# A change to a kernel

A Trainium2 kernel in raw Bass. Each change is traced through the code before it is run; then its result is given, and at the end why.

## The inputs

From the reference program:

~~~python
D_MODEL = 1024
BATCH = 1
SEQ = 512
DEPTH = 1
DEC_BATCH = 8
DEC_SEQ = 1
PAST_LEN = 1024
PAGE_SIZE = 128
ATTN_WIDTH = D_MODEL // 2
MLSTM_WIDTH = D_MODEL - ATTN_WIDTH
A_HEAD_DIM = 64
A_HEADS = ATTN_WIDTH // A_HEAD_DIM
M_HEADS = 4
M_HEAD_DIM = MLSTM_WIDTH // M_HEADS
MOBA_BLOCK = 256
MOBA_TOPK = 3
Q_CHUNK = 64
MLSTM_CHUNK = 64
D_FF = 4 * D_MODEL
RMS_EPS = 1e-6
NEG_INF = float('-inf')
OFF_QA = 0
OFF_KA = ATTN_WIDTH
OFF_VA = 2 * ATTN_WIDTH
OFF_QM = 3 * ATTN_WIDTH
OFF_KM = OFF_QM + MLSTM_WIDTH
OFF_VM = OFF_QM + 2 * MLSTM_WIDTH
OFF_OM = OFF_QM + 3 * MLSTM_WIDTH
OFF_G = OFF_QM + 4 * MLSTM_WIDTH
IN_WIDTH = OFF_G + 2 * M_HEADS
kernel_name = 'hymba_moba_mlstm_step'
_drawn_inputs = setup_inputs
def setup_inputs(seed: int = 0) -> dict:
    key = jax.random.key(seed)
    ks = jax.random.split(key, 20)
    f32 = jnp.float32
    n_pages = PAST_LEN // PAGE_SIZE
    n_phys = (DEC_BATCH * n_pages * 5) // 4
    nrm = jax.random.normal
    x_prompt = nrm(ks[0], (BATCH, SEQ, D_MODEL), f32)
    x_sample = nrm(ks[1], (DEC_BATCH, DEC_SEQ, D_MODEL), f32)
    cache_k = nrm(ks[2], (DEPTH, n_phys, PAGE_SIZE, A_HEADS, A_HEAD_DIM), f32)
    cache_v = nrm(ks[3], (DEPTH, n_phys, PAGE_SIZE, A_HEADS, A_HEAD_DIM), f32)
    page_table = jax.random.permutation(ks[4], n_phys)[:DEC_BATCH * n_pages].reshape(DEC_BATCH, n_pages).astype(jnp.int32)
    state_C = 2.0 * nrm(ks[5], (DEPTH, DEC_BATCH, M_HEADS, M_HEAD_DIM, M_HEAD_DIM), f32)
    state_n = 2.0 * nrm(ks[6], (DEPTH, DEC_BATCH, M_HEADS, M_HEAD_DIM), f32)
    state_m = nrm(ks[7], (DEPTH, DEC_BATCH, M_HEADS), f32)
    ln1_w = 1.0 + 0.05 * nrm(ks[8], (DEPTH, D_MODEL), f32)
    w_in = nrm(ks[9], (DEPTH, D_MODEL, IN_WIDTH), f32) * D_MODEL ** -0.5
    b_i = 0.1 * nrm(ks[10], (DEPTH, M_HEADS), f32)
    b_f = 3.0 + 0.5 * nrm(ks[11], (DEPTH, M_HEADS), f32)
    b_gates = jnp.concatenate([b_i, b_f], axis=-1)
    mlstm_norm_w = 1.0 + 0.05 * nrm(ks[12], (DEPTH, MLSTM_WIDTH), f32)
    w_out = nrm(ks[13], (DEPTH, ATTN_WIDTH + MLSTM_WIDTH, D_MODEL), f32) * D_MODEL ** -0.5
    ln2_w = 1.0 + 0.05 * nrm(ks[14], (DEPTH, D_MODEL), f32)
    w_up = nrm(ks[15], (DEPTH, D_MODEL, D_FF), f32) * D_MODEL ** -0.5
    w_down = nrm(ks[16], (DEPTH, D_FF, D_MODEL), f32) * D_FF ** -0.5
    lnf_w = 1.0 + 0.05 * nrm(ks[17], (D_MODEL,), f32)
    return {'x_prompt': x_prompt, 'x_sample': x_sample, 'cache_k': cache_k, 'cache_v': cache_v,
            'page_table': page_table, 'state_C': state_C, 'state_n': state_n, 'state_m': state_m,
            'ln1_w': ln1_w, 'w_in': w_in, 'b_gates': b_gates, 'mlstm_norm_w': mlstm_norm_w,
            'w_out': w_out, 'ln2_w': ln2_w, 'w_up': w_up, 'w_down': w_down, 'lnf_w': lnf_w}
def setup_inputs(seed=0):
    import zlib
    import numpy as np
    out = dict(_drawn_inputs(seed))
    spreads = {}
    factors = {'mlstm_norm_w': 2.926}
    for name, (base, spread) in spreads.items():
        noise = np.random.default_rng([zlib.crc32(name.encode()), seed]).standard_normal(out[name].shape)
        drawn = base * np.exp(spread * noise) if base else spread * noise
        out[name] = __import__('jax').numpy.asarray(drawn.astype(out[name].dtype))
    for name, factor in factors.items():
        out[name] = (out[name] * factor).astype(out[name].dtype)
    return out
~~~

## The kernel

This version passes the check below. Parts that the changes do not touch are left out, as marked.

~~~python
from contextlib import ExitStack
import numpy as np
import concourse.bass as bass
from concourse import mybir
ALU = mybir.AluOpType
ACT = mybir.ActivationFunctionType
AX = mybir.AxisListType
F32 = mybir.dt.float32
F32R = mybir.dt.float32r
I32 = mybir.dt.int32
P = 128
D = 1024
KT = D // P
SEQ = 512
NT = SEQ // P
NS = 8
TOK = SEQ + NS
HALF = TOK // 2
AH, AD = 8, 64
MH, MD = 4, 128
PAGES, PAGE = 8, 128
AW = AH * AD
EPS = 1e-6
MASKED = -1e30
ASCALE = AD ** -0.5
MSCALE = MD ** -0.5
QA, KA, VA, QM, KM, VM, OM = (4 * i for i in range(7))
GATE_COL = 28 * P
IN_ORDER = [c + t for c in (QA, QM, KM, VM, KA, VA, OM) for t in range(4)]
N_IN, N_OUT = 28, 8
G_OUT = N_IN
G_MLP = N_IN + N_OUT
QUARTERS = 4
# ... lines 34 to 39 stand in the diff
def z_ready(c):
    return made_at(IN_ORDER.index(c))
def plan():
    tasks = [[] for _ in range(G_MLP)]
    def at(g, *names):
        tasks[g] += names
    at(1, ("rows",))
# ... lines 47 to 60 stand in the diff
    at(18, ("sm_r", 3), ("sm_c", 4), ("tok", KM, 2), ("tok", KM, 3), ("sm_c", 5), ("sm_r", 4), ("ml_a", 0))
# ... lines 62 to 65 left out
    at(23, ("gate",), ("ml_t", 3), ("ml_mc", 0), ("ml_mc", 1))
# ... lines 67 to 92 stand in the diff
        jobs[key] = len(jobs)
# ... lines 94 to 97 left out
    job("gates", 1)
# ... lines 99 to 110 stand in the diff
    return tasks, jobs
TASKS, JOBS = plan()
def build(nc, x_prompt, x_sample, cache_k, cache_v, page_table, state_C, state_n, state_m, ln1_w, w_in,
# ... lines 114 to 117 left out
    with ctx:
        ctx.enter_context(nc.allow_non_contiguous_dma(reason="a few hundred elements of gates and states"))
        end = [BASE]
        def place(name, shape, dt=F32, at=None):
            size = 4
            for n in shape[1:]:
                size *= n
            off = end[0] if at is None else at
            t = nc.alloc_sbuf_tensor_at(name, shape, dt, offset=off)
            if at is None:
                end[0] = off + (size + 31) // 32 * 32
            return t, off
        raw, _ = place("raw", [P, 2, KT, 2 * P])
        w_hi, _ = place("w_hi", [P, WSLOTS, KT, P], F32R)
        w_lo, _ = place("w_lo", [P, WSLOTS, KT, P], F32R)
        act_hi, _ = place("act_hi", [P, KT, TOK], F32R)
        act_lo, _ = place("act_lo", [P, KT, TOK], F32R)
        zT, z_at = place("zT", [P, N_IN, TOK])
        h_hi, _ = place("h_hi", [P, KT, TOK], F32R, at=z_at)
        h_lo, _ = place("h_lo", [P, KT, TOK], F32R, at=z_at + 4 * KT * TOK)
        tail_at = z_at + 4 * 2 * KT * TOK
# ... lines 139 to 145 stand in the diff
        om_at = z_at + 4 * OM * TOK
        qs_tok, _ = place("qs_tok", [NS, AW], at=om_at)
        vs_tok, _ = place("vs_tok", [NS, AW], at=om_at + 4 * AW)
        k_stage, _ = place("k_stage", [P, 2, AW], at=om_at + 8 * AW)
        xT, x_at = place("xT", [P, KT, TOK])
        rows, _ = place("rows", [4, 6, TOK], at=x_at)
        att = 1280
        mA, _ = place("mA", [P, 2, att], at=x_at)
        m_h, _ = place("m_h", [P, NT, MD], at=x_at + 8 * att)
        m_kw, _ = place("m_kw", [P, NT, MD], at=x_at + 8 * att + 2048)
        sm_at = x_at + 8 * att + 4096
        sm_b, _ = place("sm_b", [P, MH, 3, NS], at=sm_at)
        sm_kw, _ = place("sm_kw", [P, MH, NS], at=sm_at + 384)
        sm_n, _ = place("sm_n", [P, NS, MH], at=sm_at + 512)
        sm_q, _ = place("sm_q", [P, NS, MH], at=sm_at + 640)
        sm_h, _ = place("sm_h", [P, NS, MH], at=sm_at + 768)
        sm_t, _ = place("sm_t", [P, NS, MH], at=sm_at + 896)
        n_rows, _ = place("n_rows", [NS * MH, MD], at=sm_at + 1024)
        n_new_rows, _ = place("n_new_rows", [NS * MH, MD], at=sm_at + 1536)
        pr, _ = place("pr", [P, 2, att], at=x_at)
        pT, _ = place("pT", [P, att], at=x_at + 8 * att)
        kv, kv_at = place("kv", [P, PAGES, AW])
        x_tok, _ = place("x_tok", [P, NT, D], at=kv_at)
        x_tok2, _ = place("x_tok2", [P, NT, D], at=kv_at)
# ... lines 170 to 176 stand in the diff
        t_at = prod_at + 4096
        gate, _ = place("gate", [P, NS, 4, AH], at=t_at)
        gate_min, _ = place("gate_min", [P, NS, AH], at=t_at + 1024)
        taken, _ = place("taken", [P, NS, AH], at=t_at + 1280)
        page_max, _ = place("page_max", [P, NS, AH], at=t_at + 1536)
        own, _ = place("own", [P, NS, AH], at=t_at + 1792)
# ... lines 183 to 202 stand in the diff
        ones, _ = place("ones", [P, 1])
        even, _ = place("even", [P, 2])
        par, _ = place("par", [P, 20])
        ss, _ = place("ss", [P, 8])
        rs, _ = place("rs", [P, 8])
        power, _ = place("power", [P, 1])
        g_col, _ = place("g_col", [P, 2, NT, MH])
        MS, _ = place("MS", [P, MH])
        w_end, _ = place("w_end", [P, MH, NT])
        m_den, _ = place("m_den", [P, NT])
        m_ss, _ = place("m_ss", [P, NT])
        m_rs, _ = place("m_rs", [P, NT])
        m_s, _ = place("m_s", [4, NS])
        y_ss, _ = place("y_ss", [P, NT + 1, 2])
        y_ms, _ = place("y_ms", [P, NT + 1])
        y_rs, _ = place("y_rs", [P, NT + 1])
        nc_col, _ = place("nc_col", [P, MH])
        rmax, _ = place("rmax", [P, 2, NT])
        nmax, _ = place("nmax", [P, 2, NT])
        rsum, _ = place("rsum", [P, 2, NT])
        rrec, _ = place("rrec", [P, 2, NT])
        bias_i, _ = place("bias_i", [4, 1])
        bias_f, _ = place("bias_f", [P, 1])
        m0_row, _ = place("m0_row", [4, NS])
        s_rows, _ = place("s_rows", [4, 3, NS])
        pt, _ = place("pt", [1, NS * PAGES], I32)
        assert end[0] <= nc.sbuf_usable_end, (end[0], nc.sbuf_usable_end)
        acc = ctx.enter_context(nc.psum_tensor("acc", [P, 4, 512], F32))
        scr = ctx.enter_context(nc.psum_tensor("scr", [P, 4, 512], F32))
        def sem(name):
            return ctx.enter_context(nc.semaphore(name))
# ... lines 234 to 258 left out
        s_ident_ok = sem("ident_ok")
# ... lines 260 to 270 left out
        s_w_hi_ok = sem("w_hi_ok")
        s_w_lo_ok = sem("w_lo_ok")
        s_half_done = sem("half_done")
        s_acc_evac = sem("acc_evac")
# ... lines 275 to 296 left out
        s_ml_hr = sem("ml_hr")
# ... lines 298 to 310 stand in the diff
        s_hs_lo = sem("hs_lo")
# ... lines 312 to 315 left out
        s_out_small = sem("out_small")
# ... lines 317 to 321 left out
        s_pool_chain = sem("pool_chain")
# ... lines 323 to 330 left out
        def bank(*key):
            return scr[:, JOBS[key] % 4, :]
        def open_job(pe, *key):
            n = JOBS[key]
            if n >= 4:
                pe.wait_ge(scr_free[n % 4], n // 4)
            return scr[:, n % 4, :]
        def full(eng, *key):
            eng.wait_ge(s_scr_full, JOBS[key] + 1)
            return bank(*key)
        def free(ins, *key):
            ins.then_inc(scr_free[JOBS[key] % 4], 1)
        def evacuated(eng, *key):
            n = JOBS[key]
            eng.wait_ge(scr_free[n % 4], n // 4 + 1)
        def lookahead(g):
            return g + AHEAD if g + AHEAD < N_MAIN else None
# ... lines 348 to 353 stand in the diff
                sp.dma_start(x_tok[:, i, :], x_prompt[0, i * P:(i + 1) * P, :]).then_inc(x_in[i], 16)
            def unit(r, src, first=True):
                if r >= 2:
                    sp.wait_ge(s_w_lo_ok, 2 * (r - 1))
                sp.dma_start(raw[:, r % 2, :, :], src.rearrange("(k p) n -> p k n", p=P))\
                  .then_inc(raw_in[r % 2], 16)
# ... lines 360 to 372 stand in the diff
            in_unit(1)
            sp.wait_ge(s_pt_in, 16)
# ... lines 375 to 383 left out
            unit(14, w_out[0, :, 0:2 * P])
# ... lines 385 to 394 stand in the diff
            sp.dma_start(lnf_b[:, :], lnf_w.rearrange("(o n) -> o n", o=1).broadcast_to([P, D])
# ... lines 396 to 410 left out
            for i in range(NT + 1):
                evacuated(sp, "yt", i, 0)
                evacuated(sp, "yt", i, 1)
                if i < NT:
                    sp.dma_start(y_prompt[0, i * P:(i + 1) * P, :], y_out[:, i % 2, :]).then_inc(st_y[i % 2], 16)
                else:
                    sp.dma_start(y_sample[:, 0, :], y_out[0:NS, i % 2, :]).then_inc(st_y[i % 2], 16)
            sp.wait_ge(s_y_st0, 48)
# ... lines 419 to 438 stand in the diff
            def to_tok(key, tiles, cols, n):
                out = open_job(pe, *key)
                for t in range(4):
                    mm = pe.transpose(out[0:n, t * P:(t + 1) * P], zT[:, tiles + t, cols], ident[:, :])
# ... lines 443 to 449 stand in the diff
            for j in range(KT):
# ... lines 451 to 473 left out
            def task(name, *a):
# ... lines 475 to 604 left out
                                   page_max[:, :, :].rearrange("p b h -> p (b h)"), start=True, stop=True))
# ... lines 606 to 618 stand in the diff
                    t, lo = h // 2, 64 * (h % 2)
                    for n, parts in enumerate(((0, 1), (2,), (3,))):
                        out = open_job(pe, "att_s", h, n)
                        col = 0
                        for i in parts:
# ... lines 624 to 626 left out
                            col += w
# ... lines 628 to 662 stand in the diff
                    out = open_job(pe, "xt", j, 0)
# ... lines 664 to 666 left out
                elif name == "xt_s":
                    pe.wait_ge(s_x2s_in, 16)
                    out = open_job(pe, "xt_s", 0)
                    for j in range(KT):
# ... lines 671 to 698 stand in the diff
                for t in range(16):
                    g = G_MLP + 16 * i + t
# ... lines 701 to 711 stand in the diff
            pe.wait_ge(s_acc_evac, 2 * N_MAIN)
# ... lines 713 to 720 left out
        def weight_hi(act, g, slot, r_slot, r_round):
            act.wait_ge(raw_in[r_slot], 16 * (r_round + 1))
            if not isinstance(g, int) or g >= WSLOTS:
                act.wait_ge(s_half_done, 2 * (g - WSLOTS + 1))
# ... lines 725 to 734 stand in the diff
            chain = [0]
            def link(ins):
                chain[0] += 1
                ins.then_inc(s_act_chain, 1)
                act.wait_ge(s_act_chain, chain[0])
# ... lines 740 to 775 left out
            def copy_out(dst, src, *key):
                free(act.activation(dst, src, ACT.Copy), *key)
            def task(name, *a):
# ... lines 779 to 880 left out
                elif name == "att_s":
# ... lines 882 to 884 left out
                    for n, parts in enumerate(((0, 1), (2,), (3,))):
# ... lines 886 to 888 left out
                        for i in parts:
                            w = (i + 1) * P
                            ins = act.activation(pr[:, h % 2, P_COL[i]:P_COL[i] + w], out[:, col:col + w], ACT.Exp,
                                                 scale=ASCALE, bias=nmax[:, h % 2, i:i + 1],
                                                 accum_out=rsum[:, h % 2, i:i + 1])
                            col += w
# ... lines 895 to 924 stand in the diff
                    if j == 0:
                        act.wait_ge(s_mix_lo, KT)
                        act.wait_ge(s_out_small, 16 * 5)
                    copy_out(xT[:, j, 0:SEQ], out, "xt", j, 0)
# ... lines 929 to 939 stand in the diff
            for g in range(G_MLP):
# ... lines 941 to 950 stand in the diff
                    if not last or t + AHEAD < 16:
# ... lines 952 to 978 left out
        def _(pool):
            def rsqrt(x, n, free_size):
                return pool.tensor_tensor(x, x, power[0:n, :].to_broadcast([n, free_size]), ALU.pow)
            pool.memset(ident[:, :], 0.0).then_inc(s_pool_chain, 1)
            pool.memset(causal[:, :], 0.0).then_inc(s_pool_chain, 1)
# ... lines 984 to 992 stand in the diff
                               pattern=[[-1, P]], channel_multiplier=1).then_inc(s_causal_ok, 1)
            pool.affine_select(out=even[:, 0:1], in_=even[:, 0:1], compare_op=ALU.is_ge, fill=1.0, base=-64,
                               pattern=[[1, 1]], channel_multiplier=1).then_inc(s_ident_ok, 1)
# ... lines 996 to 1008 left out
            def task(name, *a):
# ... lines 1010 to 1042 left out
                elif name == "ml_o":
# ... lines 1044 to 1055 stand in the diff
                for t in range(16):
# ... lines 1057 to 1072 left out
        def _(dve):
            chain = [0]
            def link(ins):
                chain[0] += 1
                ins.then_inc(s_dve_chain, 1)
                dve.wait_ge(s_dve_chain, chain[0])
# ... lines 1079 to 1107 left out
            def task(name, *a):
# ... lines 1109 to 1289 left out
                    free(dve.tensor_tensor(smax[:, :, :], out, own[:, :, :], ALU.max), "mx_b", 0)
# ... lines 1291 to 1297 left out
                elif name == "zsum":
                    dve.wait_ge(s_samp_exp, 2)
                    out = full(dve, "zsum", 0)[:, 0:NS * AH].rearrange("p (b h) -> p b h", b=NS)
                    free(dve.tensor_tensor(zrec[:, :, :], out, own_p[:, :, :], ALU.add), "zsum", 0)
                    evacuated(dve, "zsum", 0)
                    link(dve.reciprocal(zrec[:, :, :], zrec[:, :, :]))
# ... lines 1304 to 1322 stand in the diff
                        dve.wait_ge(s_causal_ok, 1)
                    for n, parts in enumerate(((0, 1), (2,), (3,))):
# ... lines 1325 to 1337 left out
                        dve.tensor_scalar(nmax[:, h % 2, parts[0]:parts[-1] + 1],
                                          rmax[:, h % 2, parts[0]:parts[-1] + 1], -ASCALE, None, ALU.mult)\
# ... lines 1340 to 1360 stand in the diff
                    dve.wait_ge(s_sm_end, 1)
                    evacuated(dve, "ml_t", h, 0)
                    link(dve.tensor_scalar(zT[:, OM + h, :], zT[:, OM + h, :], 1.0, None, ALU.add))
                    link(dve.reciprocal(zT[:, OM + h, :], zT[:, OM + h, :]))
# ... lines 1365 to 1380 stand in the diff
                    dve.tensor_copy(zT[:, IN_ORDER[g], half * HALF:(half + 1) * HALF],
                                    acc[:, 2 * (g % 2) + half, 0:HALF]).then_inc(s_acc_evac, 1)
            def evac_add(g, side, j, half):
                dve.wait_ge(s_half_done, 2 * g + half + 1)
                x = xT[:, j, half * HALF:(half + 1) * HALF]
                dve.tensor_tensor(x, acc[:, 2 * side + half, 0:HALF], x, ALU.add).then_inc(s_acc_evac, 1)
            for g in range(N_IN):
                if IN_ORDER[g] == VA:
                    for b in range(4):
                        dve.wait_ge(C_out[b], 32)
# ... lines 1391 to 1396 stand in the diff
            for g in range(G_OUT, G_MLP):
# ... lines 1398 to 1400 left out
                for half in range(2):
# ... lines 1402 to 1413 stand in the diff
                    for half in range(2):
                        cols = slice(half * HALF, (half + 1) * HALF)
                        if t < 8:
                            dve.wait_ge(s_half_done, 2 * g + half + 1)
# ... lines 1418 to 1455 left out
    for i, shape in enumerate(_OUTS):
# ... lines 1457 to 1460 left out
~~~

## The check

Each version is built for the chip and then run in the instruction-level simulator with its race detector on. The run must end, and the outputs must be finite and agree with the reference within bounds. A version can fail by a data race, a semaphore race, a deadlock, NaN or inf, wrong values, a read of memory that it has not written, or a refusal by the build. The simulator fills memory that was never written with NaN and refuses most reads of bytes that still belong to an earlier tile.

## Change 1, to the kernel above

~~~diff
--- before.py
+++ after.py
@@ -34,6 +34,8 @@
 N_MAIN = G_MLP + 16 * QUARTERS
 WSLOTS = 4
 AHEAD = 3
+DVE_LO = 22
+MIX_ORDER = (4, 5, 6, 7, 0, 1, 2, 3)
 BASE = 16512
 def made_at(g):
     return 2 * (g + 1)
@@ -47,14 +49,9 @@
     at(2, ("gcols",))
     at(4, ("qs_tok",))
     at(5, ("qb", 0), ("qb", 1))
-    chunk = 0
     for g in range(6, 22):
-        for _ in range(2):
-            b, c = divmod(chunk, 4)
-            at(g, ("score", b, c))
-            if c == 3 and b + 2 < NS:
-                at(g, ("qb", b + 2))
-            chunk += 1
+        if g % 2 == 0 and 8 <= g <= 18:
+            at(g, ("qb", (g - 4) // 2))
     at(16, ("sm_prep",), ("vs_tok",), ("sm_c", 0), ("sm_c", 1), ("tok", VM, 0), ("tok", VM, 1), ("sm_r", 0))
     at(17, ("sm_r", 1), ("sm_c", 2), ("tok", VM, 2), ("tok", VM, 3), ("sm_c", 3), ("sm_r", 2),
        ("tok", KM, 0), ("tok", KM, 1))
@@ -67,26 +64,32 @@
     at(24, ("mx_t",), ("own",), ("ml_mc", 2), ("ml_mc", 3), ("ks_tok",), ("tok", VA, 0), ("tok", VA, 1),
        ("tok", VA, 2), ("tok", VA, 3), ("va_s",), ("om", 0))
     at(25, ("mx_b",), ("att_s", 0), ("om", 1))
-    at(26, ("zsum",), ("att_s", 1), ("att_t", 0), ("att_o", 0), ("pv", 0), ("om", 2))
+    at(26, ("zsum",), ("om", 2))
     at(27, ("om", 3))
-    for h in range(2, AH + 1):
-        if h < AH:
-            at(27, ("att_s", h))
-        at(27, ("att_t", h - 1), ("pv", h - 1), ("att_o", h - 1))
-    at(27, ("pv_end",))
-    for j in range(KT):
-        at(27, ("mix", j))
+    for chunk in range(4 * NS):
+        at(6 + chunk // 2, ("score", chunk // 4, chunk % 4))
+    for h in range(AH):
+        at(27, ("att_d", h))
+        if h + 1 < AH:
+            at(27, ("att_s", h + 1))
+        at(27, ("pv", h), ("att_t", h), ("pv_sum", h))
+        if h >= AH - 2:
+            at(27, ("mix", 2 * (h - AH + 2)), ("mix", 2 * (h - AH + 2) + 1))
+        if h == AH - 1:
+            at(27, ("pv_end",), ("mix", 4), ("mix", 5), ("mix", 6))
+        at(27, ("att_o", h))
+    at(27, ("mix", 7))
     for j in range(KT):
         at(G_OUT + j // 2, ("xt", j))
     at(G_OUT, ("xt_s",))
-    at(33, ("ss", 0), ("ss", 1), ("ss", 2))
-    at(34, ("ss", 3), ("ss", 4), ("ss", 5))
-    at(35, ("ss", 6), ("ss", 7), ("rstd2",))
+    for j in range(KT):
+        at(min(G_OUT + j + 1, G_MLP - 1), ("x2", j))
+    at(G_MLP - 1, ("sumsq",))
     scratch = {
         "gcols": 1, "qs_tok": 1, "qb": 1, "vs_tok": 1, "tok": 1, "sm_prep": 2, "sm_c": 1, "sm_r": 1, "ml_a": 4,
         "ml_o": 2, "ml_t": 1, "ml_mc": 1, "sm_den": 1, "sm_out": 2, "ks_tok": 1, "gate": 1, "mx_t": 1,
-        "own": 1, "va_s": 1, "mx_b": 1, "zsum": 1, "att_s": 3, "att_t": 4, "att_o": 1, "pv": 1, "xt": 1,
-        "xt_s": 1,
+        "own": 1, "va_s": 1, "mx_b": 1, "zsum": 1, "att_s": 3, "att_t": 3, "att_o": 1, "pv": 1,
+        "pv_end": 1, "xt": 1, "xt_s": 1, "sumsq": 1,
     }
     jobs = {}
     def job(*key):
@@ -99,12 +102,10 @@
     for names in tasks:
         for name in names:
             n = scratch.get(name[0], 0)
-            if name[0] == "att_o" and name[1] % 2 == 1:
-                n = 2
-            if name[0] == "ss" and name[1] == 0:
-                n = 2
             for i in range(n):
                 job(*name, i)
+    job("rstd2", 0)
+    job("rstd2", 1)
     for i in range(NT + 1):
         job("yt", i, 0)
         job("yt", i, 1)
@@ -139,7 +140,11 @@
         relu, _ = place("relu", [P, 2, TOK], at=tail_at)
         relu2, _ = place("relu2", [P, 2, TOK], at=tail_at + 4 * 2 * TOK)
         rstd2, _ = place("rstd2", [P, TOK], at=tail_at + 4 * 4 * TOK)
-        x_sq, _ = place("x_sq", [P, 2, TOK], at=tail_at + 4 * 5 * TOK)
+        mix_hi, _ = place("mix_hi", [P, KT, TOK], F32R, at=z_at + 4 * KM * TOK)
+        mix_lo_att, _ = place("mix_lo_att", [P, 4, TOK], F32R, at=z_at + 4 * OM * TOK)
+        mix_lo_ml, _ = place("mix_lo_ml", [P, 4, TOK], F32R, at=z_at + 4 * KA * TOK)
+        x_sq, _ = place("x_sq", [P, 2, TOK], at=z_at + 4 * VA * TOK)
+        sq_sum, _ = place("sq_sum", [P, TOK], at=z_at + 4 * (VA + 2) * TOK)
         y_out, _ = place("y_out", [P, 2, D], at=z_at)
         y_junk, _ = place("y_junk", [P, 512], at=z_at + 4 * 2 * D)
         km_tok, _ = place("km_tok", [P, NT, AW], at=z_at + 4 * VM * TOK)
@@ -170,7 +175,6 @@
         prod, prod_at = place("prod", [P, 2, 2 * AW])
         x_s, _ = place("x_s", [NS, D], at=prod_at)
         x_s2, _ = place("x_s2", [NS, D], at=prod_at)
-        att_tok, _ = place("att_tok", [P, NT, P], at=prod_at)
         C_stage, _ = place("C_stage", [P, MH, MD], at=prod_at + 2048)
         junk, _ = place("junk", [P, D], at=x_at)
         lnf_b, _ = place("lnf_b", [P, D], at=prod_at + 4096)
@@ -183,20 +187,23 @@
         smax, _ = place("smax", [P, NS, AH], at=t_at + 2048)
         own_p, _ = place("own_p", [P, NS, AH], at=t_at + 2304)
         zrec, _ = place("zrec", [P, NS, AH], at=t_at + 2560)
-        pv_s, _ = place("pv_s", [P, NS, AH], at=t_at + 2816)
         own_prod, _ = place("own_prod", [P, 4, NS], at=t_at + 3072)
         mx_col, _ = place("mx_col", [NS * AH, 1], at=t_at + 3200)
         v_tok, _ = place("v_tok", [P, NT, AW])
         vm_tok, vm_at = place("vm_tok", [P, NT, MH, MD + 1])
         wg_hi, _ = place("wg_hi", [P, KT, P], F32R, at=vm_at)
         wg_lo, _ = place("wg_lo", [P, KT, P], F32R, at=vm_at + 4 * D)
+        p_norm, _ = place("p_norm", [P, 2, NT, P], at=vm_at)
+        pv_masked, _ = place("pv_masked", [AH, 2, AW], at=vm_at + 8 * AW)
         cs_at = z_at + 4 * VA * TOK
         Cs, _ = place("Cs", [P, 4, MH, MD], at=cs_at)
         par_rows, _ = place("par_rows", [20, P], at=cs_at)
         wg_raw, _ = place("wg_raw", [P, KT, 8], at=cs_at + 512)
         xn_s, _ = place("xn_s", [P, KT, NS], at=cs_at + 768)
         S, _ = place("S", [P, NS, PAGES, AH])
-        Qb, _ = place("Qb", [P, 2, AW])
+        Qb, qb_at = place("Qb", [P, 2, AW])
+        pv_tok, _ = place("pv_tok", [NS, AW], at=qb_at)
+        pick, _ = place("pick", [AH, 2 * NS - 1])
         M_row, _ = place("M_row", [4, TOK])
         ident, _ = place("ident", [P, P])
         causal, _ = place("causal", [P, P])
@@ -298,13 +305,18 @@
         s_ml_wend = sem("ml_wend")
         s_ml_kw = sem("ml_kw")
         s_att_nmax = sem("att_nmax")
+        s_norm_ok = sem("norm_ok")
+        s_pv_used = sem("pv_used")
+        s_pv_sum = sem("pv_sum")
+        s_pv_tok = sem("pv_tok")
         s_om_exp = sem("om_exp")
         s_gated = sem("gated")
         s_mix_hi = sem("mix_hi")
         s_mix_lo = sem("mix_lo")
         s_x1_sq = sem("x1_sq")
-        s_sq_read = sem("sq_read")
-        s_rstd_ok = sem("rstd_ok")
+        s_sq_added = sem("sq_added")
+        s_rs2_ms = sem("rs2_ms")
+        s_rs2_pow = sem("rs2_pow")
         s_x2_hi = sem("x2_hi")
         s_x2_lo = sem("x2_lo")
         s_hs_hi = sem("hs_hi")
@@ -348,6 +360,11 @@
         block = ctx.enter_context(nc.Block())
         A_COL = [0, 512, 896, 1152]
         P_COL = [0, 128, 384, 768]
+        def tiles(t):
+            return [t[:, k, :] for k in range(t.shape[1])]
+        x_parts = tiles(act_hi), tiles(act_lo)
+        h_parts = tiles(h_hi), tiles(h_lo)
+        mix_parts = tiles(mix_hi), tiles(mix_lo_att) + tiles(mix_lo_ml)
         @block.sync
         def _(sp):
             for i in range(NT):
@@ -360,13 +377,18 @@
             def in_unit(r):
                 c = IN_ORDER[2 * r] * P
                 unit(r, w_in[0, :, c:c + 2 * P])
+            def value_used(b, j):
+                if j < PAGES - 1:
+                    sp.wait_ge(s_pv_used, (PAGES - 1) * b + j + 1)
+                else:
+                    full(sp, "pv", b, 0)
             def pages(cache, b, step):
                 for j in range(PAGES):
                     page = sp.value_load(pt[0:1, b * PAGES + j:b * PAGES + j + 1], min_val=0, max_val=n_phys - 1)
                     if 1 <= step <= NS:
                         sp.wait_ge(s_kmul_ok, 4 * (step - 1) + j // 2 + 1)
                     elif step > NS:
-                        evacuated(sp, "pv", b - 1, 0)
+                        value_used(b - 1, j)
                     src = cache[0, bass.ds(page, 1), :, :, :].rearrange("o p h d -> p (o h d)")
                     sp.dma_start(kv[:, j, :], src).then_inc(kv_in[j], 16)
             in_unit(0)
@@ -385,10 +407,10 @@
             unit(15, w_out[0, :, 2 * P:4 * P])
             for b in range(1, NS):
                 pages(cache_v, b, NS + b)
-            evacuated(sp, "pv", NS - 1, 0)
             for i in range(NT):
+                value_used(NS - 1, 2 * i)
+                value_used(NS - 1, 2 * i + 1)
                 sp.dma_start(x_tok2[:, i, :], x_prompt[0, i * P:(i + 1) * P, :]).then_inc(s_x2_in, 16)
-            evacuated(sp, "att_o", AH - 1, 1)
             sp.wait_ge(s_out_C, 16 * (MH + 1))
             sp.dma_start(x_s2[:, :], x_sample[:, 0, :]).then_inc(s_x2s_in, 16)
             sp.wait_ge(s_pv_end_ok, 2)
@@ -419,20 +441,21 @@
             sp.wait_ge(s_y_st1, 32)
         @block.tensor
         def _(pe):
-            def main(g, slot, side, hi, lo, k_ready=None):
+            def main(g, slot, side, parts, k_ready=None, order=range(KT)):
+                hi, lo = parts
                 pe.wait_ge(s_w_lo_ok, g + 1)
                 for half in range(2):
                     cols = slice(half * HALF, (half + 1) * HALF)
                     if not isinstance(g, int) or g >= 2:
                         pe.wait_ge(s_acc_evac, 2 * (g - 2) + half + 1)
                     out = acc[:, 2 * side + half, 0:HALF]
-                    for k in range(KT):
+                    for n, k in enumerate(order):
                         if half == 0 and k_ready is not None:
-                            k_ready(k)
-                        pe.matmul(out, w_hi[:, slot, k, :], hi[:, k, cols], start=(k == 0), stop=False)
-                        pe.matmul(out, w_hi[:, slot, k, :], lo[:, k, cols], start=False, stop=False)
-                        mm = pe.matmul(out, w_lo[:, slot, k, :], hi[:, k, cols], start=False,
-                                       stop=(k == KT - 1))
+                            k_ready(n)
+                        pe.matmul(out, w_hi[:, slot, k, :], hi[k][:, cols], start=(n == 0), stop=False)
+                        pe.matmul(out, w_hi[:, slot, k, :], lo[k][:, cols], start=False, stop=False)
+                        mm = pe.matmul(out, w_lo[:, slot, k, :], hi[k][:, cols], start=False,
+                                       stop=(n == KT - 1))
                     mm.then_inc(s_half_done, 1)
             def done(mm):
                 mm.then_inc(s_scr_full, 1)
@@ -443,7 +466,7 @@
                 done(mm)
             def every(col, n=P):
                 return col.to_broadcast([n, P])
-            pe.wait_ge(s_ident_ok, 3)
+            pe.wait_ge(s_ident_ok, 4)
             pe.wait_ge(s_par_in, 48)
             out = open_job(pe, "param", 0)
             done(pe.transpose(out[:, 0:20], par_rows[:, :], ident[0:20, 0:20]))
@@ -606,13 +629,27 @@
                 elif name == "pv":
                     b, = a
                     pe.wait_ge(s_samp_exp, 1)
+                    out = open_job(pe, "pv", b, 0)
                     for j in range(PAGES):
                         pe.wait_ge(kv_in[j], 16 * (NS + b + 1))
-                    out = open_job(pe, "pv", b, 0)
+                        mm = pe.matmul(out[0:AH, :], S[:, b, j, :], kv[:, j, :], start=(j == 0),
+                                       stop=(j == PAGES - 1))
+                        if j < PAGES - 1:
+                            mm.then_inc(s_pv_used, 1)
+                    done(mm)
+                elif name == "pv_sum":
+                    b, = a
+                    evacuated(pe, "pv", b, 0)
+                    if b == 0:
+                        pe.wait_ge(s_acc_evac, 2 * (N_IN - 1))
+                    pe.matmul(acc[0:NS, 0, :], pick[:, NS - 1 - b:2 * NS - 1 - b], pv_masked[:, b % 2, :],
+                              start=(b == 0), stop=(b == NS - 1)).then_inc(s_pv_sum, 1)
+                elif name == "pv_end":
+                    pe.wait_ge(s_pv_tok, 1)
+                    out = open_job(pe, "pv_end", 0)
                     for t in range(4):
-                        for j in range(PAGES):
-                            mm = pe.matmul(out[:, 2 * t:2 * t + 2], kv[:, j, t * P:(t + 1) * P],
-                                           S[:, b, j, 2 * t:2 * t + 2], start=(j == 0), stop=(j == PAGES - 1))
+                        mm = pe.transpose(out[:, t * NS:(t + 1) * NS], pv_tok[:, t * P:(t + 1) * P],
+                                          ident[0:NS, 0:NS])
                     done(mm)
                 elif name == "att_s":
                     h, = a
@@ -628,35 +665,31 @@
                         done(mm)
                 elif name == "att_t":
                     h, = a
+                    pe.wait_ge(s_norm_ok, h + 1)
                     for n in range(3):
                         evacuated(pe, "att_s", h, n)
-                    for j in range(NT):
-                        out = open_job(pe, "att_t", h, j)
-                        for i in range(j, NT):
-                            mm = pe.transpose(out[:, (i - j) * P:(i - j + 1) * P],
-                                              pr[:, h % 2, P_COL[i] + j * P:P_COL[i] + (j + 1) * P], ident[:, :])
+                    for n, parts in enumerate(((0,), (1,), (2, 3))):
+                        out = open_job(pe, "att_t", h, n)
+                        for j in parts:
+                            for i in range(j, NT):
+                                col = A_COL[j] - A_COL[parts[0]] + (i - j) * P
+                                mm = pe.matmul(out[:, col:col + P],
+                                               pr[:, h % 2, P_COL[i] + j * P:P_COL[i] + (j + 1) * P],
+                                               p_norm[:, h % 2, i, :], start=True, stop=True)
                         done(mm)
                 elif name == "att_o":
                     h, = a
                     if h == 0:
                         for i in range(NT):
                             evacuated(pe, "tok", VA, i, 0)
+                    pair = slice(h // 2 * P, (h // 2 + 1) * P)
+                    out = open_job(pe, "att_o", h, 0)
                     for j in range(NT):
-                        evacuated(pe, "att_t", h, j)
-                    out = open_job(pe, "att_o", h, 0)
-                    for i in range(NT):
-                        for j in range(i + 1):
-                            mm = pe.matmul(out[:, i * AD:(i + 1) * AD],
-                                           pT[:, A_COL[j] + (i - j) * P:A_COL[j] + (i - j + 1) * P],
-                                           v_tok[:, j, h * AD:(h + 1) * AD], start=(j == 0), stop=(j == i))
+                        if j < 3:
+                            evacuated(pe, "att_t", h, j)
+                        mm = pe.matmul(out[:, j * P:SEQ], v_tok[:, j, pair], pT[:, A_COL[j]:A_COL[j] + SEQ - j * P],
+                                       start=(j == 0), stop=(j == NT - 1))
                     done(mm)
-                    if h % 2 == 1:
-                        evacuated(pe, "att_o", h, 0)
-                        evacuated(pe, "att_o", h - 1, 0)
-                        out = open_job(pe, "att_o", h, 1)
-                        for i in range(NT):
-                            mm = pe.transpose(out[:, i * P:(i + 1) * P], att_tok[:, i, :], ident[:, :])
-                        done(mm)
                 elif name == "xt":
                     j, = a
                     pe.wait_ge(s_x2_in, 16 * NT)
@@ -671,28 +704,22 @@
                         mm = pe.transpose(out[:, j * NS:(j + 1) * NS], x_s2[:, j * P:(j + 1) * P],
                                           ident[0:NS, 0:NS])
                     done(mm)
-                elif name == "ss":
-                    j, = a
-                    if j == 0:
-                        open_job(pe, "ss", 0, 0)
-                        open_job(pe, "ss", 0, 1)
-                    pe.wait_ge(s_x1_sq, j + 1)
-                    for half in range(2):
-                        mm = pe.matmul(bank("ss", 0, half)[:, 0:HALF], every(ones[:, :]),
-                                       x_sq[:, j % 2, half * HALF:(half + 1) * HALF], start=(j == 0),
-                                       stop=(j == KT - 1))
-                        if j == KT - 1:
-                            done(mm)
-                        elif half == 1:
-                            mm.then_inc(s_sq_read, 1)
+                elif name == "sumsq":
+                    pe.wait_ge(s_sq_added, KT - 1)
+                    out = open_job(pe, "sumsq", 0)
+                    for i in range(NT + 1):
+                        n = P if i < NT else NS
+                        mm = pe.matmul(out[0:n, i:i + 1], sq_sum[:, i * P:i * P + n], ones[:, :],
+                                       start=True, stop=True)
+                    done(mm)
             for g in range(N_IN):
-                main(g, g % WSLOTS, g % 2, act_hi, act_lo)
+                main(g, g % WSLOTS, g % 2, x_parts)
                 for name in TASKS[g]:
                     task(*name)
             for g in range(G_OUT, G_MLP):
                 def mixed(k):
                     pe.wait_ge(s_mix_lo, k + 1)
-                main(g, g % WSLOTS, g % 2, act_hi, act_lo, mixed if g == G_OUT else None)
+                main(g, g % WSLOTS, g % 2, mix_parts, mixed if g == G_OUT else None, MIX_ORDER)
                 for name in TASKS[g]:
                     task(*name)
             def quarter(i, first):
@@ -701,11 +728,20 @@
                     if t < 8:
                         def normed(k):
                             pe.wait_ge(s_x2_lo, k + 1)
-                        main(g, t % WSLOTS, t % 2, act_hi, act_lo, normed if first and t == 0 else None)
+                        main(g, t % WSLOTS, t % 2, x_parts, normed if first and t == 0 else None)
+                        if first and t == 0:
+                            pe.wait_ge(s_rs2_pow, 2)
+                            for half, parts in enumerate((range(NT), (NT,))):
+                                out = open_job(pe, "rstd2", half)
+                                for n, i in enumerate(parts):
+                                    m = P if i < NT else NS
+                                    mm = pe.matmul(out[:, n * P:n * P + m], every(rs[0:m, i:i + 1], m),
+                                                   ident[0:m, 0:m], start=True, stop=True)
+                                done(mm)
                     else:
                         def hidden(k):
                             pe.wait_ge(s_hs_lo, 8 * i + k + 1)
-                        main(g, t % WSLOTS, t % 2, h_hi, h_lo, hidden if t == 8 else None)
+                        main(g, t % WSLOTS, t % 2, h_parts, hidden if t == 8 else None)
             quarter(0, True)
             with pe.Fori(1, QUARTERS) as i:
                 quarter(i, False)
@@ -725,10 +761,10 @@
             side = slot % 2
             act.activation(w_hi[:, slot, :, :], raw[:, r_slot, :, side * P:(side + 1) * P], ACT.Copy)\
                .then_inc(s_w_hi_ok, 1)
-        def weight_lo(pool, g, slot, r_slot):
-            pool.wait_ge(s_w_hi_ok, g + 1)
+        def weight_lo(eng, g, slot, r_slot):
+            eng.wait_ge(s_w_hi_ok, g + 1)
             side = slot % 2
-            pool.tensor_tensor(w_lo[:, slot, :, :], raw[:, r_slot, :, side * P:(side + 1) * P],
+            eng.tensor_tensor(w_lo[:, slot, :, :], raw[:, r_slot, :, side * P:(side + 1) * P],
                                w_hi[:, slot, :, :].bitcast(F32), ALU.subtract).then_inc(s_w_lo_ok, 1)
         @block.scalar
         def _(act):
@@ -895,30 +931,29 @@
                         free(ins, "att_s", h, n)
                 elif name == "att_t":
                     h, = a
-                    for j in (0, 2):
-                        out = full(act, "att_t", h, j)
-                        w = SEQ - j * P
-                        copy_out(pT[:, A_COL[j]:A_COL[j] + w], out[:, 0:w], "att_t", h, j)
+                    copy_out(pT[:, 0:A_COL[1]], full(act, "att_t", h, 0), "att_t", h, 0)
+                    copy_out(pT[:, A_COL[2]:att], full(act, "att_t", h, 2)[:, 0:att - A_COL[2]], "att_t", h, 2)
                 elif name == "att_o":
                     h, = a
-                    if h % 2 == 1:
-                        copy_out(zT[:, QA + h // 2, 0:SEQ], full(act, "att_o", h, 1), "att_o", h, 1)
+                    own_rows = slice(64 * (h % 2), 64 * (h % 2) + 64)
+                    out = full(act, "att_o", h, 0)
+                    copy_out(zT[own_rows, QA + h // 2, 0:SEQ], out[own_rows, :], "att_o", h, 0)
                 elif name == "om":
                     h, = a
                     act.wait_ge(s_acc_evac, z_ready(OM + h))
                     act.activation(zT[:, OM + h, :], zT[:, OM + h, :], ACT.Exp, scale=-1.0).then_inc(s_om_exp, 1)
                 elif name == "mix":
-                    j, = a
-                    if j == 0:
-                        act.wait_ge(s_half_done, 2 * N_IN)
+                    n, = a
+                    j = MIX_ORDER[n]
+                    if j < 4:
                         act.wait_ge(s_pv_end_ok, 2)
-                    if j < 4:
-                        evacuated(act, "att_o", 2 * j + 1, 1)
+                        evacuated(act, "att_o", 2 * j, 0)
+                        evacuated(act, "att_o", 2 * j + 1, 0)
                         src = zT[:, QA + j, :]
                     else:
                         act.wait_ge(s_gated, j - 3)
                         src = zT[:, QM + j - 4, :]
-                    act.activation(act_hi[:, j, :], src, ACT.Copy).then_inc(s_mix_hi, 1)
+                    act.activation(mix_hi[:, j, :], src, ACT.Copy).then_inc(s_mix_hi, 1)
                 elif name == "xt":
                     j, = a
                     out = full(act, "xt", j, 0)
@@ -929,11 +964,13 @@
                 elif name == "xt_s":
                     copy_out(xT[:, :, SEQ:TOK], full(act, "xt_s", 0)[:, 0:KT * NS].rearrange("p (j b) -> p j b", j=KT),
                              "xt_s", 0)
-                elif name == "ss":
+                elif name == "x2":
                     j, = a
                     act.wait_ge(s_acc_evac, 2 * (G_OUT + j + 1))
+                    act.activation(act_hi[:, j, :], xT[:, j, :], ACT.Copy, scale=par[:, 8 + j:9 + j])\
+                       .then_inc(s_x2_hi, 1)
                     if j >= 2:
-                        act.wait_ge(s_sq_read, j - 1)
+                        act.wait_ge(s_sq_added, max(j - 2, 1))
                     act.activation(x_sq[:, j % 2, :], xT[:, j, :], ACT.Square).then_inc(s_x1_sq, 1)
             def load_state(b):
                 act.dma_start(Cs[:, b % 4, :, :], state_C[0, b].rearrange("h d e -> d h e")).then_inc(C_in[b % 4], 16)
@@ -941,10 +978,6 @@
                 split(g + AHEAD)
                 for name in TASKS[g]:
                     task(*name)
-            act.wait_ge(s_half_done, 2 * G_MLP)
-            for j in range(KT):
-                act.activation(act_hi[:, j, :], xT[:, j, :], ACT.Copy, scale=par[:, 8 + j:9 + j])\
-                   .then_inc(s_x2_hi, 1)
             def quarter(i, last):
                 for t in range(16):
                     g = G_MLP + 16 * i + t
@@ -984,9 +1017,11 @@
             pool.memset(ones[:, :], 1.0).then_inc(s_ones_ok, 1)
             pool.memset(power[:, :], -0.5).then_inc(s_pool_chain, 1)
             pool.memset(even[:, :], 0.0).then_inc(s_pool_chain, 1)
+            pool.memset(pick[:, :], 0.0).then_inc(s_pool_chain, 1)
             pool.memset(wg_hi[:, :, :].bitcast(F32), 0.0).then_inc(s_wg_zero, 1)
             pool.memset(wg_lo[:, :, :].bitcast(F32), 0.0).then_inc(s_wg_zero, 1)
-            pool.wait_ge(s_pool_chain, 4)
+            pool.wait_ge(s_pool_chain, 5)
+            pool.memset(pick[:, NS - 1:NS], 1.0).then_inc(s_ident_ok, 1)
             pool.affine_select(out=ident[:, :], in_=ident[:, :], compare_op=ALU.not_equal, fill=1.0, base=0,
                                pattern=[[-1, P]], channel_multiplier=1).then_inc(s_ident_ok, 1)
             pool.affine_select(out=causal[:, :], in_=causal[:, :], compare_op=ALU.is_ge, fill=MASKED, base=0,
@@ -1044,12 +1079,17 @@
                     h, = a
                     pool.wait_ge(s_ml_ms, h + 1)
                     rsqrt(m_rs[:, :], P, NT).then_inc(s_ml_pow, 1)
-                elif name == "rstd2":
-                    evacuated(pool, "ss", 0, 0)
-                    evacuated(pool, "ss", 0, 1)
-                    rsqrt(rstd2[:, :], P, TOK).then_inc(s_rstd_ok, 1)
+                elif name == "sumsq":
+                    pool.wait_ge(s_rs2_ms, 1)
+                    evacuated(pool, "sumsq", 0)
+                    rsqrt(rs[:, 0:NT], P, NT).then_inc(s_rs2_pow, 1)
+                    rsqrt(rs[0:NS, NT:NT + 1], NS, 1).then_inc(s_rs2_pow, 1)
             for g in range(G_MLP):
-                weight_lo(pool, g + AHEAD, (g + AHEAD) % WSLOTS, (g + AHEAD) // 2 % 2)
+                n = g + AHEAD
+                if n >= DVE_LO:
+                    if n == DVE_LO:
+                        pool.wait_ge(s_w_lo_ok, DVE_LO)
+                    weight_lo(pool, n, n % WSLOTS, n // 2 % 2)
                 for name in TASKS[g]:
                     task(*name)
             def quarter(i, last):
@@ -1304,19 +1344,40 @@
                 elif name == "pv":
                     b, = a
                     out = full(dve, "pv", b, 0)
-                    free(dve.tensor_copy(pv_s[:, b, :], out[:, 0:AH]), "pv", b, 0)
+                    if b >= 2:
+                        dve.wait_ge(s_pv_sum, b - 1)
+                    free(dve.tensor_tensor(pv_masked[:, b % 2, :].rearrange("p (h d) -> p h d", h=AH),
+                                           out[0:AH, :].rearrange("p (h d) -> p h d", h=AH),
+                                           ident[0:AH, 0:AH].unsqueeze(2).to_broadcast([AH, AH, AD]), ALU.mult),
+                         "pv", b, 0)
                 elif name == "pv_end":
-                    for b in range(NS):
-                        evacuated(dve, "pv", b, 0)
+                    dve.wait_ge(s_pv_sum, NS)
+                    dve.wait_ge(s_out_small, 16 * 5)
+                    dve.tensor_copy(pv_tok[:, :], acc[0:NS, 0, :]).then_inc(s_pv_tok, 1)
+                    out = full(dve, "pv_end", 0)
                     for odd in range(2):
                         rows64 = slice(64 * odd, 64 * odd + 64)
                         def by_tile(x):
                             return x[rows64, :, :].rearrange("p b (t o) -> p t b o", o=2)[:, :, :, odd]
                         tmp = own_prod[rows64, :, :]
                         link(dve.tensor_tensor(tmp, zT[rows64, VA:VA + 4, SEQ:TOK], by_tile(own_p), ALU.mult))
-                        link(dve.tensor_tensor(tmp, tmp, by_tile(pv_s), ALU.add))
+                        cache_part = out[rows64, 0:4 * NS].rearrange("p (t b) -> p t b", t=4)
+                        ins = dve.tensor_tensor(tmp, tmp, cache_part, ALU.add)
+                        if odd == 0:
+                            link(ins)
+                        else:
+                            free(ins, "pv_end", 0)
+                            evacuated(dve, "pv_end", 0)
                         dve.tensor_tensor(zT[rows64, QA:QA + 4, SEQ:TOK], tmp, by_tile(zrec), ALU.mult)\
                            .then_inc(s_pv_end_ok, 1)
+                elif name == "att_d":
+                    h, = a
+                    for n in range(3):
+                        evacuated(dve, "att_s", h, n)
+                    link(dve.reciprocal(rrec[:, h % 2, :], rsum[:, h % 2, :]))
+                    dve.tensor_tensor(p_norm[:, h % 2, :, :], ident[:, :].unsqueeze(1).to_broadcast([P, NT, P]),
+                                      rrec[:, h % 2, :].unsqueeze(2).to_broadcast([P, NT, P]), ALU.mult)\
+                       .then_inc(s_norm_ok, 1)
                 elif name == "att_s":
                     h, = a
                     if h == 0:
@@ -1340,21 +1401,10 @@
                            .then_inc(s_att_nmax, 1)
                 elif name == "att_t":
                     h, = a
-                    for j in (1, 3):
-                        out = full(dve, "att_t", h, j)
-                        w = SEQ - j * P
-                        free(dve.tensor_copy(pT[:, A_COL[j]:A_COL[j] + w], out[:, 0:w]), "att_t", h, j)
-                elif name == "att_o":
-                    h, = a
-                    for n in range(3):
-                        evacuated(dve, "att_s", h, n)
-                    link(dve.reciprocal(rrec[:, h % 2, :], rsum[:, h % 2, :]))
-                    out = full(dve, "att_o", h, 0)[:, 0:NT * AD].rearrange("p (i d) -> p i d", i=NT)
-                    if h % 2 == 0 and h >= 2:
-                        full(dve, "att_o", h - 1, 1)
-                    free(dve.tensor_tensor(att_tok[:, :, AD * (h % 2):AD * (h % 2) + AD], out,
-                                           rrec[:, h % 2, :].unsqueeze(2).to_broadcast([P, NT, AD]), ALU.mult),
-                         "att_o", h, 0)
+                    if h >= 1:
+                        full(dve, "att_o", h - 1, 0)
+                    out = full(dve, "att_t", h, 1)
+                    free(dve.tensor_copy(pT[:, A_COL[1]:A_COL[2]], out[:, 0:A_COL[2] - A_COL[1]]), "att_t", h, 1)
                 elif name == "om":
                     h, = a
                     dve.wait_ge(s_om_exp, h + 1)
@@ -1365,16 +1415,30 @@
                     dve.tensor_tensor(zT[:, QM + h, :], zT[:, QM + h, :], zT[:, OM + h, :], ALU.mult)\
                        .then_inc(s_gated, 1)
                 elif name == "mix":
+                    n, = a
+                    j = MIX_ORDER[n]
+                    dve.wait_ge(s_mix_hi, n + 1)
+                    src = zT[:, QA + j, :] if j < 4 else zT[:, QM + j - 4, :]
+                    dve.tensor_tensor(mix_parts[1][j], src, mix_hi[:, j, :].bitcast(F32), ALU.subtract)\
+                       .then_inc(s_mix_lo, 1)
+                elif name == "x2":
                     j, = a
-                    dve.wait_ge(s_mix_hi, j + 1)
-                    src = zT[:, QA + j, :] if j < 4 else zT[:, QM + j - 4, :]
-                    dve.tensor_tensor(act_lo[:, j, :], src, act_hi[:, j, :].bitcast(F32), ALU.subtract)\
-                       .then_inc(s_mix_lo, 1)
-                elif name == "rstd2":
-                    for half in range(2):
-                        out = full(dve, "ss", 0, half)
-                        free(dve.tensor_scalar(rstd2[:, half * HALF:(half + 1) * HALF], out[:, 0:HALF], 1.0 / D,
-                                               EPS, ALU.mult, ALU.add), "ss", 0, half)
+                    dve.wait_ge(s_x2_hi, j + 1)
+                    dve.scalar_tensor_tensor(out=act_lo[:, j, :], in0=xT[:, j, :], scalar=par[:, 8 + j:9 + j],
+                                             in1=act_hi[:, j, :].bitcast(F32), op0=ALU.mult, op1=ALU.subtract)\
+                       .then_inc(s_x2_lo, 1)
+                    if j >= 1:
+                        dve.wait_ge(s_x1_sq, j + 1)
+                        if j >= 2:
+                            dve.wait_ge(s_sq_added, j - 1)
+                        so_far = x_sq[:, 0, :] if j == 1 else sq_sum[:, :]
+                        dve.tensor_tensor(sq_sum[:, :], so_far, x_sq[:, j % 2, :], ALU.add).then_inc(s_sq_added, 1)
+                elif name == "sumsq":
+                    out = full(dve, "sumsq", 0)
+                    dve.tensor_scalar(rs[:, 0:NT], out[:, 0:NT], 1.0 / D, EPS, ALU.mult, ALU.add)\
+                       .then_inc(s_rs2_ms, 1)
+                    free(dve.tensor_scalar(rs[0:NS, NT:NT + 1], out[0:NS, NT:NT + 1], 1.0 / D, EPS, ALU.mult,
+                                           ALU.add), "sumsq", 0)
             def evac_copy(g):
                 for half in range(2):
                     dve.wait_ge(s_half_done, 2 * g + half + 1)
@@ -1391,6 +1455,11 @@
                 if IN_ORDER[g] == OM:
                     dve.wait_ge(s_k_out0, 32)
                     dve.wait_ge(s_k_out1, 32)
+                n = g + AHEAD
+                if n < DVE_LO:
+                    if n == AHEAD:
+                        dve.wait_ge(s_w_lo_ok, AHEAD)
+                    weight_lo(dve, n, n % WSLOTS, n // 2 % 2)
                 evac_copy(g)
                 for name in TASKS[g]:
                     task(*name)
@@ -1402,12 +1471,10 @@
                     evac_add(g, g % 2, j, half)
                 for name in TASKS[g]:
                     task(*name)
-            for j in range(KT):
-                dve.wait_ge(s_x2_hi, j + 1)
-                dve.scalar_tensor_tensor(out=act_lo[:, j, :], in0=xT[:, j, :], scalar=par[:, 8 + j:9 + j],
-                                         in1=act_hi[:, j, :].bitcast(F32), op0=ALU.mult, op1=ALU.subtract)\
-                   .then_inc(s_x2_lo, 1)
-            dve.wait_ge(s_rstd_ok, 1)
+            free(dve.tensor_copy(rstd2[:, 0:SEQ], full(dve, "rstd2", 0)), "rstd2", 0)
+            free(dve.tensor_copy(rstd2[:, SEQ:TOK], full(dve, "rstd2", 1)[:, 0:NS]), "rstd2", 1)
+            evacuated(dve, "rstd2", 0)
+            evacuated(dve, "rstd2", 1)
             with dve.Fori(0, QUARTERS) as i:
                 for t in range(16):
                     g = G_MLP + 16 * i + t
~~~

### Trace

1. Diff in order.
 - Constants and plan: `DVE_LO`, `MIX_ORDER`; qb/score reordered; `att_d`, `pv_sum`, `x2`, `sumsq` added; scratch counts changed, and `rstd2` becomes two jobs.
 - SBUF: `mix_hi` on zT tiles 16–23, `mix_lo_att` on 24–27, `mix_lo_ml` on 4–7, `x_sq` on 8–9, `sq_sum` on 10; `p_norm` and `pv_masked` over `vm_tok`; `pv_tok` over `Qb`; new `pick`; `att_tok` and `pv_s` gone.
 - Semaphores: norm, pv, sq and rs2 semaphores added; `s_sq_read`, `s_rstd_ok` gone.
 - SP: per-page `value_used`.
 - PE: `main` takes lists and an order; pv, `pv_sum` (acc bank 0), `pv_end`, att_t by diagonal, att_o transposed, sumsq, rstd2.
 - ACT: att copies, mix, x2. Pool: `pick`, sumsq, late weights. DVE: the matching tasks and early weights.

2. Weight split. Does `s_w_lo_ok` have two unordered writers? DVE first waits `s_w_lo_ok, AHEAD`, then makes n=3 at g=0 through n=21 at g=18. Pool at n=22 (g=19) waits for 22. The handover is ordered both ways, given that the unprinted prologue makes 0–2 on Pool. Can DVE block at the top of g? It needs w_hi(g+3); ACT needs `s_half_done` 2g, so main g-1. PE needs evacuations up to g-3 for that, and DVE has made them. No cycle.

3. Reordered keys. Chunks 0–3 (b=0) run at g=6,7; qb 2 comes first in g=8, after them; qb 7 is at 18, its scores at 20,21. Each reuse of the two Qb slots follows the score two back, and every engine walks the same list, so job numbers agree.

4. Value pages. For batch b, PE increments `s_pv_used` for j=0..6. `value_used(b,j)` waits 7b+j+1: (0,0) is 1, (3,4) is 26, (7,6) is 56. Page 7 uses the completed pv job. `x_tok2` tile i covers kv pages 2i and 2i+1, exactly the two waited on.

5. pv arithmetic. S transposed gives eight head rows by 512 columns. DVE multiplies by the 8x8 identity broadcast over 64, so only own-head columns survive. `pick[:, 7-b:15-b]` has its column of ones at local index b, so row b of acc receives the head sum. `pv_masked` reuse at b=2 waits `s_pv_sum` 1, for pv_sum 0. `pick` is zeroed, Pool waits for five chain increments (ident, causal, power, even, pick), then sets column 7; PE waits for four `s_ident_ok`. The printed lines show three of those four increments, and only one line more is needed from what the old count of 3 included.

6. Does the sum in acc bank 0 meet a main matmul? Main 26 used banks 0,1; pv_sum 0 waits `s_acc_evac` 54 = 2·27, its second half. Main 27 uses banks 2,3. Main 28 returns to bank 0 only after PE's pv_end waited `s_pv_tok`, which follows DVE's copy. Under the Trainium skill's PSUM page, start clears bits in the accessed bank and quadrants; no other start lands in bank 0 between b=0 and b=7. The accumulation survives.

7. Attention. `att_d(h)` waits all three att_s evacuations, links the reciprocal and writes p_norm slot h%2. Slot reuse: DVE at h=2 has passed full att_t(1,1), whose cumulative count follows all of att_t(0). att_t is pr-block.T times diag: keys by queries, each query scaled. Columns for parts (2,3) are 0–255 and 256–383; the copy takes 1280-896=384. att_o contracts v_tok's pair against pT; j=0 starts all 512 columns and j=1..3 add narrower tails. ACT copies own 64 rows. pT reuse: ACT passed att_o(h-1) in order, and DVE waits `full(att_o, h-1)`.

8. Ring of four scr banks at h=7: pv, att_t 0–2, pv_end, att_o. DVE frees pv and T1, ACT frees T0 and T2, before pv_end needs them. ACT mix 4–6 wait `s_pv_end_ok` 2 ahead of ACT's att_o(7); PE's pv_end is issued before att_o(7), so this resolves. They read pairs 0,1,2, heads 0–5, already evacuated; mix 7 follows att_o(7).

9. DVE's pv_end also waits `s_out_small` 80. Could the DMAs feeding it lie behind `s_pv_end_ok`? The issuing lines are left out; printed SP lines before that wait issue none. No cycle is shown.

10. Mix overlays. mix 0,1 (j=4,5) overwrite KA tiles 0,1, heads 0–3, at h=6; mix 2,3 overwrite heads 4–7 at h=7. DVE has already done `full` on att_s(7) in its h=6 task. mix_hi 4–7 covers VM and km_tok; ml_mc users are at g≤24, and ACT's later full waits follow bank reuse beyond those jobs. mix_lo_att covers OM; it is written for n≥4, after ACT waited all four `s_gated`. MIX_ORDER feeds matmuls n=0..7 with waits n+1, matching. All eight tiles are ready as used.

11. vm_tok overlay: p_norm is 2·4·128·4=4096 bytes, pv_masked 4096; vm_tok has 8256. The only net allocation is pick, 64 bytes. pv_tok takes 2048 of Qb's 4096.

12. pv_end layout: pv_tok transposes give columns (t,b), matching own_prod. One PSUM input per DVE instruction, with rows64 starts equal throughout, as the Trainium skill's VectorE page asks. The odd half's free plus `evacuated` replaces the link.

13. x2 and the squares. act_hi is free: input mains ended, and mix lives in zT. x2(j) waits evacuation 2(28+j+1). x_sq slots: j=2 waits sq_added 1, j=4 waits 2, j=7 waits 5, each the reader of that slot. DVE's sums increment seven times; PE waits for 7. x_sq in VA starts after acc_evac 58, which follows DVE's pv_end reads.

14. sumsq/rstd2. Four columns of 128 tokens and one of 8; DVE fills only written rows; Pool raises rs in two instructions, PE waits 2. The diagonal trick: broadcast rs[0:m] against identity gives rs[q] in all partitions, 512 then 8 columns. rstd2 lies on mix_hi[4]; DVE writes after full rstd2, after main 36, so mix reads ended. h_lo over sq_sum comes after that as well: the hidden layer depends on rstd2. Main 36 needs no rstd2 itself, so PE's order is not circular.

15. Removed waits: att_tok's wait on x_s2 goes with the buffer; `s_half_done 2*N_IN` guarded act_hi, now unused there; `2*G_MLP` is replaced by tile waits. Nothing is left unguarded.

16. Weighing: no fault follows from the printed lines. The riskiest access is pv_sum's accumulation in acc bank 0, closed by `pe.wait_ge(s_acc_evac, 2 * (N_IN - 1))` and `pe.wait_ge(s_pv_tok, 1)`. The remaining doubt is the unprinted source of `s_out_small` and unseen readers of overlaid tiles. The forecast is a pass.

Verdict before the run: it passes the check (chance of passing: 77 in 100).

### Result

The version deadlocked.

~~~text
DeadlockException: Deadlock detected!
simulate(): machine quiescent with 9 timeline(s) still parked — deadlock:
  Core 0: PL waits for ACT, ACT waits for DVE, DVE waits for PE, PE waits for PL.
  The program has branches, so an instruction said to be still to come may never run.
  Core 0: PL is stuck at I-8081 (TensorTensor, kernel.py:1103): hs_hi (Sem181) is 1 and must be >= 2. ACT I-7517 (Activation, kernel.py:992) adds 1 on each pass of its loop, and ACT is stuck in that loop at I-7530; 15 more instructions would add to it.
  Core 0: ACT is stuck at I-7530 (Activation, kernel.py:991): acc_evac (Sem140) is 74 and must be >= 76. DVE I-9260 (TensorScalarPtr, kernel.py:1487) adds 1 on each pass of its loop, and DVE is stuck in that loop at I-9272; 31 more instructions would add to it.
  Core 0: DVE is stuck at I-9272 (TensorScalarPtr, kernel.py:1487): half_done (Sem139) is 74 and must be >= 75. PE I-5170 (Matmult, kernel.py:457) would add 1, but comes 24 instructions after I-5146, where PE is stuck; 61 more instructions would add to it.
  Core 0: PE is stuck at I-5146 (EventSemaphore, just before kernel.py:455): w_lo_ok (Sem138) is 41 and must be >= 102. PL I-8067 (TensorTensor, kernel.py:767) adds 1 on each pass of its loop, and PL is stuck in that loop at I-8081; 28 more instr
~~~

## Trying a fix

PE is stuck at the weight wait of a main matmul: `w_lo_ok` is 41 and must be >= 102. `half_done` is 74, so mains 0 to 36 are complete and PE is starting g = 37, whose wait should be 38. In PE's `quarter(0, True)`, the new `for n, i in enumerate(parts)` rebinds the parameter `i`. Its last value, from `(NT,)`, is 4. The next t then makes `g = G_MLP + 16 * i + t` equal to 36 + 64 + 1 = 101, and `main` waits for 102. DVE lacks `half_done` 75, ACT lacks `acc_evac` 76, and PL lacks `hs_hi` 2, so no more weights come. The message's last line is cut. The repair must keep the quarter number through all sixteen steps, also for `hidden`'s `8 * i + k + 1`; renaming the token-tile variable does so and changes no instruction of the `rstd2` jobs. The same-named loop in `sumsq` rebinds nothing needed.

~~~diff
--- before.py
+++ after.py
@@ -734,7 +734,7 @@
                             for half, parts in enumerate((range(NT), (NT,))):
                                 out = open_job(pe, "rstd2", half)
-                                for n, i in enumerate(parts):
-                                    m = P if i < NT else NS
-                                    mm = pe.matmul(out[:, n * P:n * P + m], every(rs[0:m, i:i + 1], m),
+                                for n, tile in enumerate(parts):
+                                    m = P if tile < NT else NS
+                                    mm = pe.matmul(out[:, n * P:n * P + m], every(rs[0:m, tile:tile + 1], m),
                                                    ident[0:m, 0:m], start=True, stop=True)
                                 done(mm)
~~~

With `i` left at 0, main 37 waits for `w_lo_ok` 38, and 41 is already there. PE can then add `half_done` 75, which frees DVE, ACT and PL in turn, and `hidden` waits for 1 to 8 in the first quarter. No semaphore, count or buffer is added. The risk is a second fault past main 37, hidden so far: the hidden layer's overlays or the final values. That part is mostly unchanged code, so a pass is likely. Chance of passing: 90 in 100.

The patched version passed the check.

The run confirms that with `i` kept, PE passes main 37 and the whole program ends with values within bounds; the patched version was not run on a chip. The patch cures the fault and gives up nothing: the `rstd2` matmuls, their order and every wait in that block stay as the change wrote them. Saving the quarter number under another name before the loop, and using that name for `g` and in `hidden`, would also do.

## Why change 1 failed

The deciding rule is Python's scoping: a `for` target inside a function is a local name of that function, so it rebinds an argument of the same name, and the value stays after the loop. Before the change the printed body of PE's `quarter` looped only over `t`, and nothing in it rebound `i`.

`N_MAIN` is 36 + 64 = 100, so one increment per weight tile could never have met the wait. A chip would hang too: the wait is in the emitted program, and the hang page of the Trainium skill lists unsatisfiable semaphore waits as a cause.

The trace in hindsight. Step 14 is where it went wrong. It checked the columns and operands of the rstd2 loop and closed with "Main 36 needs no rstd2 itself, so PE's order is not circular." It took the emitting loop to have no effect past `done(mm)`, and never ran t=1, although the header `def quarter(i, first):` and the line that computes `g` are both printed. The pass in step 16 rested on that omission, and its sentence that no fault follows from the printed lines is false.

Step 8 is loose: of the h=7 jobs, pv_end reuses only pv's bank and att_o reuses that of att_t 0, so pv_end does not need all four freed. Its conclusion does not depend on that. The doubts in step 16 about `s_out_small` and overlaid tiles are not what stopped the run, and the patched version passed without touching either.

To carry over. When a change inserts a loop into Python code that emits instructions, check whether its loop names rebind an argument or another local name used later, and compute the semaphore values of the next trip after the insertion.
